# A change to a kernel

A Trainium2 kernel in Tile. Each change is traced through the code before it is run; then its result is given, and at the end why.

## The inputs

From the reference program:

~~~python
D_MODEL = 1024
BATCH = 1
SEQ = 1024
DEPTH = 2
NORM_EPS = 1e-6
GDN_HEADS = 4
GDN_HEAD_DIM = 128
GDN_WIDTH = GDN_HEADS * GDN_HEAD_DIM
GDN_CHUNK = 64
CONV_WIDTH = 4
GDN_COLS = 4 * GDN_WIDTH + 2 * GDN_HEADS
RWKV_HEADS = 8
RWKV_HEAD_DIM = 64
RWKV_WIDTH = RWKV_HEADS * RWKV_HEAD_DIM
DECAY_LORA = 64
AAA_LORA = 64
GATE_LORA = 128
RWKV_COLS = 3 * RWKV_WIDTH + DECAY_LORA + AAA_LORA + GATE_LORA
RWKV_GN_EPS = 64e-5
MIX_WIDTH = GDN_WIDTH + RWKV_WIDTH
LRU_WIDTH = D_MODEL
LRU_BLOCKS = 4
LRU_BLOCK = LRU_WIDTH // LRU_BLOCKS
LRU_C = 8.0
D_FF = -(-8 * D_MODEL // (3 * 256)) * 256
kernel_name = 'hybrid_gdn_rwkv7_rglru_block'
~~~

The reference program's inputs, by name, type and shape:

~~~text
x: float32 [1, 1024, 1024]
c: float32 [1, 1024]
norm_pre: float32 [2, 2, 1024]
norm_post: float32 [2, 2, 1024]
ada_w: float32 [2, 2, 1024, 3072]
ada_b: float32 [2, 2, 3072]
ffn_w_gate: float32 [2, 1024, 2816]
ffn_w_up: float32 [2, 1024, 2816]
ffn_w_down: float32 [2, 2816, 1024]
mix_w_in: float32 [1, 1024, 3848]
mix_w_out: float32 [1, 1024, 1024]
gdn_conv_w: float32 [1, 4, 1536]
gdn_a_log: float32 [1, 4]
gdn_dt_bias: float32 [1, 4]
gdn_norm_w: float32 [1, 128]
rwkv_mu: float32 [1, 1792]
rwkv_w0: float32 [1, 512]
rwkv_w2: float32 [1, 64, 512]
rwkv_a0: float32 [1, 512]
rwkv_a2: float32 [1, 64, 512]
rwkv_g2: float32 [1, 128, 512]
rwkv_k_k: float32 [1, 512]
rwkv_k_a: float32 [1, 512]
rwkv_r_k: float32 [1, 8, 64]
rwkv_ln_w: float32 [1, 512]
rwkv_ln_b: float32 [1, 512]
lru_w_in: float32 [1, 1024, 2048]
lru_conv_w: float32 [1, 4, 1024]
lru_conv_b: float32 [1, 1024]
lru_wa: float32 [1, 4, 256, 256]
lru_ba: float32 [1, 1024]
lru_wx: float32 [1, 4, 256, 256]
lru_bx: float32 [1, 1024]
lru_lambda: float32 [1, 1024]
lru_w_out: float32 [1, 1024, 1024]
~~~

## The kernel

This version passes the check below. Parts that the changes do not touch are left out, as marked.

~~~python
import math
from contextlib import ExitStack
from itertools import chain
import numpy as np
import concourse.bass as bass
import concourse.tile as tile
from concourse import mybir
from concourse._compat import with_exitstack
F32 = mybir.dt.float32
F32R = mybir.dt.float32r
F16 = mybir.dt.float16
BF16 = mybir.dt.bfloat16
AF = mybir.ActivationFunctionType
ALU = mybir.AluOpType
PSUM = bass.MemoryType.PSUM
DRAM = bass.MemoryType.DRAM
T, D, DFF = 1024, 1024, 2816
TH = 512
KD = D // 128
NF = DFF // 128
NORM_EPS = 1e-6
GN_EPS = 64e-5
EXPM05 = math.exp(-0.5)
MIX0 = 14
COUNTS = ((33, 24, 13), (25, 28, 25))
F_BANKS = ("mm", "mm", "es", "sb", "sa", "sa", "sa", "sb")
M_BANKS = ("mm", "mm", "es", "sa", "mm", "mm", "es", "sa")
G_TAGS = ("p",) * 6 + ("s1",) * 4 + ("cy",) * 6 + ("ar",) * 2 + ("s2",) * 2 + ("e",) * 2
NC32 = 832
G_LEVELS = 7
R_LEVELS = 6
NC16 = 128 + 64 + G_LEVELS * 128 + R_LEVELS * 64 + 512
def make_constants():
    p = np.arange(128)[:, None]
    f = np.arange(128)[None, :]
    f64 = np.arange(64)[None, :]
    q = p % 64
    ident = (p == f)
    ones = np.ones((128, 128))
    blk = (p // 64 == f // 64)
    incl = (p <= f)
    below = (p > f)
    bk = np.concatenate([q < f64, q <= f64], 1)
    i64 = (q == f64)
    reset = np.broadcast_to(np.arange(512)[None, :] % 64 != 0, (128, 512))
    parts = [ident, ones, blk, incl, below, bk, i64]
    lev = [ident, i64]
    for n in range(G_LEVELS):
        s = 1 << n
        lev.append((p // (2 * s) == f // (2 * s)) & ((p // s) % 2 == 1) & ((f // s) % 2 == 0))
    for n in range(R_LEVELS):
        s = 1 << n
        lev.append((q // (2 * s) == f64 // (2 * s)) & ((f64 // s) % 2 == 1) & ((q // s) % 2 == 0))
    return np.concatenate([np.asarray(a, np.float32) for a in parts + lev + [reset]], 1)
class Block:
    def __init__(self, ctx, tc, a, out, dbg=None):
        self.ctx, self.tc, self.nc, self.a, self.out = ctx, tc, tc.nc, a, out
        self.dbg = dbg or {}
        self.n = 0
        self.run()
    def nm(self, s):
        self.n += 1
        return f"{s}_{self.n}"
    def pool(self, name, space=None):
        if space is None:
            return self.ctx.enter_context(self.tc.tile_pool(name=name, bufs=1))
        return self.ctx.enter_context(self.tc.tile_pool(name=name, bufs=1, space=space))
    def t(self, tag, shape, dt=F32, bufs=None):
        return self.pools[tag][0].tile(list(shape), dt, name=self.nm(tag), tag=tag, bufs=bufs or self.pools[tag][1])
    def tags(self, pool, **bufs):
        for k, b in bufs.items():
            self.pools[k] = (pool, b)
    def mm(self, out, lhsT, rhs, start=True, stop=True):
        self.nc.tensor.matmul(out, lhsT=lhsT, rhs=rhs, start=start, stop=stop)
    def tr(self, out, in_, n=128):
        self.nc.tensor.transpose(out, in_, self.ident[:n, :n])
    def act(self, out, in_, func, bias=0.0, scale=1.0, accum_out=None):
        if accum_out is not None:
            return self.nc.scalar.activation(out, in_, func, bias=bias, scale=scale, accum_out=accum_out)
        return self.nc.scalar.activation(out, in_, func, bias=bias, scale=scale)
    def split(self, full, tag, eng=None):
        hi, lo = self.pair(tag)
        self.nc.vector.tensor_copy(hi, full)
        (eng or self.nc.vector).tensor_tensor(lo, full, hi, ALU.subtract)
        return hi, lo
    def rsqrt(self, ps, scale, eps_col, tag="e"):
        n = ps.shape[-1]
        s = self.t(tag, [128, n])
        self.act(s, ps, AF.Identity, bias=eps_col, scale=scale)
        y = self.t(tag, [128, n])
        self.act(y, s, AF.Abs_reciprocal_sqrt)
        q = self.t(tag, [128, n])
        self.act(q, y, AF.Square)
        self.nc.vector.scalar_tensor_tensor(s, s, -0.5, q, ALU.mult, ALU.mult)
        self.nc.vector.scalar_tensor_tensor(q, s, 1.5, y, ALU.add, ALU.mult)
        return q
    def load_w(self, w, c0, nk=KD, n=128, tag=None):
        nc = self.nc
        step = 512 // n
        out = []
        for k0 in range(0, nk, step):
            m = min(step, nk - k0)
            wf = self.t("wf", [128, step, n])[:, :m]
            nc.sync.dma_start(wf, w[k0 * 128:(k0 + m) * 128, c0:c0 + n].rearrange("(k p) c -> p k c", p=128))
            wh = self.t(tag or "wh", [128, step, n], F32R)[:, :m]
            wl = self.t(tag or "wl", [128, step, n], F32R)[:, :m]
            nc.scalar.copy(wh, wf)
            (nc.gpsimd if self.pool_lo else nc.vector).tensor_tensor(wl, wf, wh, ALU.subtract)
            out += [(wh[:, k], wl[:, k]) for k in range(m)]
        return out
    def now(self, steps):
        while True:
            try:
                next(steps)
            except StopIteration as e:
                return e.value
    def together(self, tasks):
        done = [0] * len(tasks)
        left = list(range(len(tasks)))
        out = [None] * len(tasks)
        while left:
            j = min(left, key=lambda j: done[j] / tasks[j][1])
            try:
                next(tasks[j][0])
                done[j] += 1
            except StopIteration as e:
                out[j] = e.value
                left.remove(j)
        self.counts = done
        return out
    def gemm_fm(self, ps, w, xs):
        self.now(self.gemm_steps(ps, w, xs))
    def gemm_steps(self, ps, w, xs):
        nk = len(xs)
        for k in range(nk):
            (wh, wl), (xh, xl) = w[k], xs[k]
            self.mm(ps, wh, xh, start=(k == 0), stop=False)
            self.mm(ps, wh, xl, start=False, stop=False)
            self.mm(ps, wl, xh, start=False, stop=(k == nk - 1))
            yield
    def run(self):
        nc, a = self.nc, self.a
        self.pools = {}
        self.bg = iter(())
        self.pool_lo = False
        self.c = self.pool("const")
        main = self.pool("main")
        self.tags(main, wf=2, wh=3, wl=3, ht=16, yx=9, sm1=6, ss=8, e=8, jk=1)
        psum = self.pool("psum", PSUM)
        self.tags(psum, mm=2, es=1, sa=3, sb=2)
        x1, x2, x3, mT = [self.dram(n) for n in ("x1", "x2", "x3", "mT")]
        with ExitStack() as self.ctx:
            self.tags(self.pool("start"), a0=6, k0=12, k1=1)
            self.setup_columns()
            xs = self.normed(a["x"][0], 0, True)
            hs, AB = self.first_h(xs)
            self.setup_constants()
            self.mixer_params(a["mix_w_in"][0])
        with ExitStack() as self.ctx:
            self.tags(self.pool("work"), p=12, ar=2, s1=8, h16=6, cy=12, s2=4, ch=6, sg=2, gp=4, st=2, gb=2, ad=3, egc=3,
                      **{f"S{i}": 1 for i in range(8)})
            hs, AB, late = self.mixer(a["x"][0], x1, mT, hs, AB)
            self.layers(hs, AB, x1, x2, x3, late)
    def pair(self, tag):
        if tag == "ar":
            u = self.t(tag, [128, 2, 512], F32R)
            return u[:, 0], u[:, 1]
        return self.t(tag, [128, 512], F32R), self.t(tag, [128, 512], F32R)
    def tick(self, n=1):
        for _ in range(n):
            next(self.bg, None)
    def drain(self):
        for _ in self.bg:
            pass
    def dram(self, name):
        return self.ctx.enter_context(self.tc.tile_pool(name="d" + name, bufs=1, space=DRAM)).tile([T, D], F32, name=name)
    def setup_constants(self):
        nc, a, c = self.nc, self.a, self.c
        k16 = c.tile([128, NC16], F16, name="k16")
        for j in range(0, NC16, 512):
            n = min(512, NC16 - j)
            st = self.t("k0", [128, 512])
            nc.sync.dma_start(st[:, :n], a["consts"][:, NC32 + j:NC32 + j + n])
            nc.vector.tensor_copy(k16[:, j:j + n], st[:, :n])
        self.id16 = k16[:, 0:128]
# ... lines 186 to 190 left out
    def setup_columns(self):
        nc, a, c = self.nc, self.a, self.c
        rows = lambda ap, pat, **kw: ap.rearrange(pat, **kw)
        kt = self.t("k1", [128, 384])
        nc.sync.dma_start(kt, a["consts"][:, 128:512])
        k32 = c.tile([128, 448], F32, name="k32")
        nc.sync.dma_start(k32[:, 0:128], a["consts"][:, 0:128])
        nc.sync.dma_start(k32[:, 128:448], a["consts"][:, 512:NC32])
        kr = c.tile([128, 384], F32R, name="kr")
        nc.vector.tensor_copy(kr, kt)
# ... lines 201 to 203 left out
        cc = self.t("k0", [128, 128])
        nc.sync.dma_start(cc[0:8], a["c"].rearrange("o (k p) -> (o k) p", p=128))
        pcc = self.t("mm", [128, 512])
        self.tr(pcc[:, 0:8], cc[0:8], 8)
        sc = c.tile([128, 8], F32, name="sc")
        self.act(sc, pcc[:, 0:8], AF.Silu)
        self.sc = sc
        s1 = self.t("k0", [128, 128])
        nc.scalar.dma_start(s1[0:32], rows(a["norm_pre"], "l s (k p) -> (l s k) p", p=128))
        nc.scalar.dma_start(s1[32:128], rows(a["ada_b"], "l s (k p) -> (l s k) p", p=128))
        s2 = self.t("k0", [128, 128])
# ... lines 215 to 221 left out
        for name, pat, n in spec:
            src = a[name].rearrange("o (k h) d -> (o k) (h d)", h=2) if pat is None else rows(a[name], pat, p=128)
            nc.scalar.dma_start(s2[r:r + n], src)
            off[name] = r
# ... lines 226 to 229 left out
        for name in ("lru_conv_b", "lru_ba", "lru_bx", "lru_lambda"):
            nc.scalar.dma_start(s3[r3:r3 + 8], rows(a[name], "o (k p) -> (o k) p", p=128))
            off3[name] = r3
            r3 += 8
        pc = self.t("mm", [128, 512])
        self.tr(pc[:, 0:128], s1)
        self.tr(pc[:, 128:128 + r], s2[:r], r)
        self.tr(pc[:, 256:256 + r3], s3[:r3], r3)
        cols = c.tile([128, 384], F32, name="cols")
        nc.vector.tensor_copy(cols[:, 0:128 + r], pc[:, 0:128 + r])
# ... lines 240 to 245 left out
        dv = c.tile([128, 64], F32, name="dv")
# ... lines 247 to 276 left out
    def softplus(self, x, n):
        nc = self.nc
        y = self.t("sm1", [128, n])
        self.act(y, x, AF.Abs)
        self.act(y, y, AF.Exp, scale=-1.0)
        l = self.softplus_rest(y, n)
        nc.vector.scalar_tensor_tensor(l, x, 0.0, l, ALU.max, ALU.add)
        return l
    def first_h(self, xs):
        nc = self.nc
        ab = self.c.tile([128, 32], F32, name="ab00")
        A, B = ab[:, 16:24], ab[:, 0:8]
# ... lines 289 to 303 left out
        def rest(cb):
            acc, row = sums.pop(cb)
            self.ada_sum(ab, acc, cb, 0, 0, row)
        part = lambda n: self.to_h(xs, A, B, range(4 * n, 4 * n + 4), ("mm", "sb"), True)
# ... lines 308 to 311 left out
        hs = part(0)
# ... lines 313 to 316 left out
    def ada_add(self, acc, st, k):
        nc = self.nc
        if k == 0:
            nc.vector.tensor_scalar(acc, st, self.sc[:, 0:1], 0.0, ALU.mult, ALU.add)
        else:
            nc.vector.scalar_tensor_tensor(acc, st, self.sc[:, k:k + 1], acc, ALU.mult, ALU.add)
    def ada_sum(self, ab, acc, cb, l, s, row=None):
        nc = self.nc
        nb = self.adab(l, s)
        ps = self.t("es", [128, 512])
        for m in range(4):
            self.mm(ps[:, m:m + 1], acc[:, m * 128:(m + 1) * 128], self.ones[:, 0:1], stop=row is None)
            if row is not None:
                self.mm(ps[:, m:m + 1], row[0:1, m * 128:(m + 1) * 128], self.ones[0:1, 0:1], start=False)
        nc.vector.tensor_tensor(ab[:, cb * 4:cb * 4 + 4], ps[:, 0:4], nb[:, cb * 4:cb * 4 + 4], ALU.add)
        if cb in (2, 3):
            o = 4 * cb - 8
            nc.vector.scalar_tensor_tensor(ab[:, 16 + o:20 + o], ab[:, 8 + o:12 + o], 1.0, self.pre(l, s)[:, o:o + 4], ALU.add, ALU.mult)
    def ada_steps(self, l, s, tag, blocks, res, gtag):
        nc, a = self.nc, self.a
        w = a["ada_w"][l, s]
        if 0 in blocks:
            ab = self.c.tile([128, 32], F32, name=f"ab{l}{s}")
# ... lines 340 to 364 left out
    def load_x(self, x, t, tag="yx"):
        out = []
        for j in range(2):
            u = self.t(tag, [128, 512])
            self.nc.sync.dma_start(u, x[t * 128:(t + 1) * 128, j * 512:(j + 1) * 512])
            out.append(u)
        return out
    def rstd(self, ss):
        nc = self.nc
        r = self.t("sm1", [128, 1])
        nc.vector.tensor_tensor(r, ss[:, 0:1], ss[:, 1:2], ALU.add)
        nc.vector.tensor_scalar(r, r, 1.0 / D, NORM_EPS, ALU.mult, ALU.add)
        nc.gpsimd.tensor_tensor(r, r, self.mhalf[:, 0:1], ALU.pow)
        return r
    def square_sum(self, x, col):
        self.act(self.t("jk", [128, 512], BF16), x, AF.Square, accum_out=col)
    def normed(self, x, h, by_act=False):
        nc = self.nc
        xs = []
# ... lines 384 to 395 left out
        return xs
    def to_h(self, xs, A, B, ks=range(KD), banks=("mm",), spread=False):
        nc = self.nc
        hs = []
        for k in ks:
            ps = self.t(banks[k % len(banks)], [128, 512])
            for t in range(4):
                self.tr(ps[:, t * 128:(t + 1) * 128], xs[t][k // 4][:, (k % 4) * 128:(k % 4) * 128 + 128])
            full = self.t("e", [128, 512])
            self.act(full, ps, AF.Identity, bias=B[:, k:k + 1], scale=A[:, k:k + 1])
            hs.append(self.split(full, "ht", nc.gpsimd if spread and k % 2 else None))
        return hs
    def prenorm(self, x, h, A, B):
        return self.to_h(self.normed(x, h), A, B)
    def down(self, lhs, w, h, x_in, x_out, Gb, banks, xtag="yx", last=False):
        nc = self.nc
        nk = w.shape[0] // 128
# ... lines 413 to 415 left out
        def prod(ps, g, w, t, k):
            (gh, gl), (wh, wl) = g, w
            sl = slice(t * 128, (t + 1) * 128)
            self.mm(ps, gh[:, sl], wh, start=(k == 0), stop=False)
            self.mm(ps, gh[:, sl], wl, start=False, stop=False)
            self.mm(ps, gl[:, sl], wh, start=False, stop=(k == nk - 1))
        def scaled(t, half):
            self.square_sum(ps[t], ss[t][:, half:half + 1])
            y = self.t("yx", [128, 512])
            nc.vector.tensor_tensor(y, ps[t], Gb[half], ALU.mult)
            ys[t][half] = y
        def finish(t):
            r = self.rstd(ss[t])
            xt = xs[t] if xs else self.load_x(x_in, 4 * h + t)
            for j in range(2):
                nc.vector.scalar_tensor_tensor(xt[j], ys[t][j], r, xt[j], ALU.mult, ALU.add)
                nc.sync.dma_start(x_out[(4 * h + t) * 128:(4 * h + t + 1) * 128, j * 512:(j + 1) * 512], xt[j])
        for half in range(2):
# ... lines 434 to 456 left out
    def ffn(self, l, h, hs):
        nc, a = self.nc, self.a
        gs = []
        for f in range(NF):
# ... lines 461 to 466 left out
            nc.vector.tensor_tensor(g, pu, g, ALU.mult)
            gs.append(self.split(g, G_TAGS[f]))
            self.tick()
        return gs, a["ffn_w_down"][l]
    def lru(self, h, hs):
        nc, a = self.nc, self.a
        tt, stt, ts = nc.vector.tensor_tensor, nc.vector.scalar_tensor_tensor, nc.vector.tensor_scalar
        w = a["lru_w_in"][0]
        col = self.col
        E = lambda: self.t("e", [128, 512])
        if h == 0:
# ... lines 478 to 480 left out
            self.cp = self.c.tile([128, 32], F32, name="cp")
# ... lines 482 to 485 left out
            self.carry = self.c.tile([128, 8], F32, name="carry")
        def branch(b):
            out = []
            for m in (2 * b, 2 * b + 1):
                ps = self.now(self.proj(w, 1024 + 128 * m, hs))
                cv = self.with_tail(ps, m, h)
                y = self.conv(ps, cv, lambda j: col["lru_conv_w"][:, 8 * j + m:8 * j + m + 1], col["lru_conv_b"][:, m:m + 1], "cy")
                out.append((y, self.split(y, "s1")))
            return out
        ys = []
        nxt = branch(0)
        for b in range(4):
            xb, xp = zip(*nxt)
            if b < 3:
                nxt = branch(b + 1)
            ms = (2 * b, 2 * b + 1)
            rs, gs = [], []
            for i, m in enumerate(ms):
                for out, wn, o2 in ((rs, "lru_wa", 16), (gs, "lru_wx", 24)):
                    ps = self.t("sa", [128, 512])
                    self.gemm_fm(ps, self.load_w(a[wn][0, b], 128 * i, 2), xp)
                    o = E()
                    self.act(o, ps, AF.Tanh, scale=0.5, bias=self.cp[:, o2 + m:o2 + m + 1])
                    out.append(o)
            zs = []
            for i, m in enumerate(ms):
                z = self.t("cy", [128, 512])
                ps = self.now(self.proj(w, 128 * m, hs))
                self.act(z, ps, AF.Square, scale=0.044715 ** 0.5)
                stt(z, z, 1.0, ps, ALU.add, ALU.mult)
                self.act(z, z, AF.Tanh, scale=(2 / math.pi) ** 0.5)
                stt(z, z, 1.0, ps, ALU.add, ALU.mult)
                zs.append(z)
            for i, m in enumerate(ms):
                stt(xb[i], gs[i], 1.0, xb[i], ALU.add, ALU.mult)
                self.act(gs[i], rs[i], AF.Exp, scale=self.cp[:, m:m + 1], bias=self.cp[:, m:m + 1])
                self.act(rs[i], rs[i], AF.Tanh, scale=self.cp[:, 8 + m:9 + m], bias=self.cp[:, 8 + m:9 + m])
            for r, g in zip(rs, gs):
                stt(r, g, 1.0, r, ALU.add, ALU.mult)
                stt(g, r, 2.0, r, ALU.add, ALU.mult)
                self.act(g, g, AF.Sqrt, scale=-1.0)
            for i, m in enumerate(ms):
                r, g = rs[i], gs[i]
                stt(xb[i], xb[i], 0.5, g, ALU.mult, ALU.mult)
                ts(r, r, 1.0, 0.0, ALU.add, ALU.add)
                nc.vector.tensor_tensor_scan(g, r, xb[i], 0.0 if h == 0 else self.carry[:, m:m + 1], ALU.mult, ALU.add)
                if h == 0:
                    nc.vector.tensor_copy(self.carry[:, m:m + 1], g[:, 511:512])
                stt(g, g, 0.5, zs[i], ALU.mult, ALU.mult)
                ys.append(self.split(g, "p" if m < 6 else "ar"))
        return ys, a["lru_w_out"][0]
    def layers(self, hs, AB, x1, x2, x3, late):
        out = self.out[0]
        subs = [(lambda h, hs: self.ffn(0, h, hs), x1, x2), (self.lru, x2, x3), (lambda h, hs: self.ffn(1, h, hs), x3, out)]
        ids = [(0, 1), (1, 0), (1, 1)]
        res = [dict() for _ in subs]
        for n, (body, x_in, x_out) in enumerate(subs):
            if n == 0:
                self.bg = chain(self.ada_steps(0, 1, "ad", (4, 5), res[0], "st"), self.ada_steps(1, 0, "ad", range(6), res[1], "gb"))
            else:
                self.bg = self.ada_steps(*ids[n + 1], "ad", range(6), res[n + 1], "st") if n + 1 < len(subs) else iter(())
            for h in range(2):
                self.pool_lo = n == 1
                gs, wd = body(h, hs)
                self.pool_lo = False
                if h == 0:
                    late()
                    hs = self.prenorm(x_in, 1, *AB)
                elif n + 1 < len(subs):
                    self.drain()
                    AB = res[n + 1]["A"], res[n + 1]["B"]
                    hs = self.prenorm(x_out, 0, *AB)
                self.down(lambda k: gs[k], wd, h, x_in, x_out, res[n]["G"], F_BANKS if n or h else F_BANKS[4:] + F_BANKS[:4],
                          "p", n + 1 == len(subs) and h == 1)
                late = lambda: None
    def mixer(self, x, x_out, mT, hs, AB):
        nc, a, c = self.nc, self.a, self.c
        w = a["mix_w_in"][0]
        self.tails = c.tile([128, 26, 3], F32, name="tails")
        r0, r1 = {}, {}
        self.bg = chain(self.ada_steps(0, 0, "ad", (4, 5), r0, "gb"), self.ada_steps(0, 1, "ad", range(4), r1, None))
        self.S = {}
        self.pool_lo = True
        groups = [(h, i) for h in range(2) for i in (0, 4, 1, 5, 2, 6, 3, 7)]
        one, two = {}, {}
        half = {}
        def inputs(n, hs):
            h, i = groups[n]
            if i == 0:
                if h:
                    hs = self.prenorm(x, h, *AB)
                self.hs = hs
                half["sc"] = self.gdn_scalars(hs)
                yield
            if i < 4:
                return (yield from self.gdn(w, hs, half["sc"], i, h))
            if i == 4:
                half["lora"] = yield from self.rwkv_lora(w, hs, h)
            return (yield from self.rwkv(w, hs, *half["lora"], i - 4, h))
        def second(n, steps):
            h, i = groups[n]
            o = yield from steps
            nc.sync.dma_start(mT[i * 128:(i + 1) * 128, h * 512:(h + 1) * 512], o)
            if "o" in self.dbg:
                nc.sync.dma_start(self.dbg["o"][i * 128:(i + 1) * 128, h * 512:(h + 1) * 512], o)
        self.hs = hs
        for n in range(len(groups) + 2):
            if n == len(groups):
                hs = self.prenorm(x_out, 0, *AB)
            if n == MIX0:
                self.drain()
                self.mix_out(0, x, x_out, mT, r0["G"], M_BANKS)
                AB = r1["A"], r1["B"]
            tasks, kinds = [], []
            if n >= 2:
                kind = groups[n - 2][1] >= 4
                tasks.append((second(n - 2, two.pop(n - 2)()), COUNTS[kind][2]))
                kinds.append(2)
            if 1 <= n <= len(groups):
                kind = groups[n - 1][1] >= 4
                tasks.append((one.pop(n - 1)(), COUNTS[kind][1]))
                kinds.append(1)
            if n < len(groups):
                kind = groups[n][1] >= 4
                tasks.append((inputs(n, self.hs), COUNTS[kind][0]))
                kinds.append(0)
            for kind, res in zip(kinds, self.together(tasks)):
                if kind == 1:
                    two[n - 1] = res
                elif kind == 0:
                    one[n] = res
            if "counts" in self.dbg:
                print(n, kinds, self.counts)
        self.pool_lo = False
        return hs, AB, lambda: self.mix_out(1, x, x_out, mT, r0["G"], F_BANKS)
    def mix_out(self, h, x, x_out, mT, Gb, banks):
        nc = self.nc
        def lhs(k):
            u = self.t("e", [128, 512])
            nc.sync.dma_start(u, mT[k * 128:(k + 1) * 128, h * 512:(h + 1) * 512])
            return self.split(u, "p" if h == 0 else "ht")
        self.down(lhs, self.a["mix_w_out"][0], h, x, x_out, Gb, banks)
    def mixer_params(self, w):
        nc, a, c = self.nc, self.a, self.c
        g2 = c.tile([128, 512], F32, name="g2")
        nc.sync.dma_start(g2, a["rwkv_g2"][0])
        w2a2 = c.tile([128, 512], F32, name="w2a2")
        nc.sync.dma_start(w2a2[0:64], a["rwkv_w2"][0])
        nc.sync.dma_start(w2a2[64:128], a["rwkv_a2"][0])
        wab = c.tile([128, KD, 8], F32, name="wab")
        nc.sync.dma_start(wab, w[:, 2048:2056].rearrange("(k p) c -> p k c", p=128))
        wabr = c.tile([128, 2, KD, 8], F32R, name="wabr")
        nc.vector.tensor_copy(wabr[:, 0], wab)
        nc.vector.tensor_tensor(wabr[:, 1], wab, wabr[:, 0], ALU.subtract)
        hd = c.tile([128, 16], F32, name="hd")
        nc.sync.dma_start(hd[:, 0:4], a["gdn_a_log"][0].partition_broadcast(128))
        nc.sync.dma_start(hd[:, 4:8], a["gdn_dt_bias"][0].partition_broadcast(128))
        self.act(hd[:, 8:12], hd[:, 0:4], AF.Exp)
        self.g2, self.w2a2, self.wabr, self.hd = g2, w2a2, wabr, hd
    def with_tail(self, ps, idx, h):
        nc = self.nc
        cv = self.t("e", [128, 515])
        if h == 0:
            nc.vector.memset(cv[:, 0:3], 0.0)
        else:
            nc.vector.tensor_copy(cv[:, 0:3], self.tails[:, idx, :])
        self.act(cv[:, 3:515], ps, AF.Copy)
        if h == 0:
            nc.vector.tensor_copy(self.tails[:, idx, :], cv[:, 512:515])
        return cv
    def proj(self, w, c0, hs):
        ps = self.t("mm", [128, 512])
        yield from self.gemm_steps(ps, self.load_w(w, c0), hs)
        self.tick()
        return ps
    def conv(self, ps, cv, wcol, bias=0.0, tag="e"):
        nc = self.nc
        y = self.t(tag, [128, 512])
        self.act(y, ps, AF.Identity, scale=wcol(3), bias=bias)
        for j in range(3):
            nc.vector.scalar_tensor_tensor(y, cv[:, j:j + 512], wcol(j), y, ALU.mult, ALU.add)
        return y
    def head_sum(self, x, mat, scale=1.0, tag="e", bank="es", more=None):
        q = self.t(tag, [128, 512])
        self.act(q, x, AF.Square, scale=scale)
        if more is not None:
            self.nc.gpsimd.tensor_tensor(q, q, more, ALU.add)
        ps = self.t(bank, [128, 512])
        self.mm(ps, mat, q)
        return ps
    def gdn_scalars(self, hs):
        nc = self.nc
        ps = self.t("mm", [128, 512])
        wh, wl = self.wabr[:, 0], self.wabr[:, 1]
        for k in range(KD):
            self.mm(ps[0:8], wh[:, k], hs[k][0], start=(k == 0), stop=False)
            self.mm(ps[0:8], wh[:, k], hs[k][1], start=False, stop=False)
            self.mm(ps[0:8], wl[:, k], hs[k][0], start=False, stop=(k == KD - 1))
        ab = self.t("e", [128, 512])
        nc.vector.tensor_copy(ab[0:8], ps[0:8])
        pt = self.t("es", [128, 512])
        for t in range(4):
            self.tr(pt[:, t * 8:t * 8 + 8], ab[0:8, t * 128:(t + 1) * 128], 8)
        o = self.t("sg", [128, 8, 16])
        x = o[:, 0, :]
        v = lambda r: r.rearrange("p (t h) -> p t h", h=4)
        pv = pt[:, 0:32].rearrange("p (t c) -> p t c", c=8)
        bc = lambda r: r.unsqueeze(1).to_broadcast([128, 4, 4])
        nc.vector.tensor_tensor(v(x), pv[:, :, 0:4], bc(self.hd[:, 4:8]), ALU.add)
        self.act(v(o[:, 1, :]), pv[:, :, 4:8], AF.Tanh, scale=0.5)
        sp = self.softplus(x, 16)
        nc.vector.scalar_tensor_tensor(v(x), v(sp), -1.0, bc(self.hd[:, 8:12]), ALU.mult, ALU.mult)
        nc.vector.tensor_scalar(o[:, 1, :], o[:, 1, :], 0.5, 0.5, ALU.mult, ALU.add)
        pg = self.t("es", [128, 512])
        self.mm(pg[:, 0:16], self.incl, x)
        self.mm(pg[:, 16:32], self.below, x)
        self.mm(pg[:, 32:48], self.ones, x)
        self.act(o[:, 2:5, :].rearrange("p a b -> p (a b)"), pg[:, 0:48], AF.Exp)
        nc.vector.scalar_tensor_tensor(o[:, 5, :], o[:, 1, :], -1.0, o[:, 2, :], ALU.mult, ALU.mult)
        nc.vector.tensor_scalar(o[:, 6, :], o[:, 1, :], 0.5, 0.0, ALU.mult, ALU.add)
        self.gp = [self.t("gp", [128, 16], F32R) for _ in range(2)]
        nc.vector.tensor_copy(self.gp[0], x)
        nc.vector.tensor_tensor(self.gp[1], x, self.gp[0], ALU.subtract)
        return o
    def gdn(self, w, hs, sc, i, h):
        q = yield from self.gdn_inputs(w, hs, i, h)
        gp = self.gp
        def first():
            c = yield from self.gdn_first(q, sc, gp, i)
            return lambda: self.gdn_second(q, sc, c, i, h)
        return first
    def gdn_inputs(self, w, hs, i, h):
        nc = self.nc
        out = []
        for n in range(3):
            ps = (yield from self.proj(w, 512 * n + 128 * i, hs))
            idx = 4 * n + i
            cv = self.with_tail(ps, idx, h)
# ... lines 724 to 744 left out
    def inverse(self, im, lev, nlev, first, one16, one32, prod, shape, tags):
        nc = self.nc
        pv = lambda ps: ps.rearrange("p (c n) -> p c n", n=shape[2])
        X = Z = None
        for n in range(nlev):
# ... lines 750 to 753 left out
            if n == 0:
                prod(pw, lv, None)
                yield
                X = self.t("h16", shape, F16)
                nc.vector.tensor_tensor(X, one16, pv(pw), ALU.subtract)
                Z = self.t("h16", shape, F16)
# ... lines 760 to 763 left out
            Y = self.t("h16", shape, F16)
            nc.vector.tensor_tensor(Y, one16, pv(pw), ALU.subtract)
            px = self.t("sa", [128, 512])
            prod(px, Z, Y)
            pz = self.t("sa", [128, 512])
            prod(pz, Y, Z)
            yield
            X = self.t(tags[0] if last else "h16", shape, F32 if last else F16)
            Z = self.t(tags[1] if last else "h16", shape, F32 if last else F16)
            nc.scalar.copy(X, pv(px))
            nc.vector.tensor_copy(Z, pv(pz))
        pr = self.t("sa", [128, 512])
        prod(pr, im, X)
        yield
        R = self.t("s1", shape)
        nc.vector.tensor_tensor(R, one32, pv(pr), ALU.subtract)
        return X, Z, R
    def gdn_first(self, q, sc, gp, i):
        nc = self.nc
        qT, kT, vT, zT = q
        S4 = [128, 4, 128]
        tl = lambda x, t: x[:, t * 128:(t + 1) * 128]
        fl = lambda x: x.rearrange("p t n -> p (t n)")
        pv = lambda ps: ps.rearrange("p (t n) -> p t n", n=128)
        bc = lambda x: x.unsqueeze(1).to_broadcast(S4)
        s = lambda row, t: sc[:, row, 4 * t + i:4 * t + i + 1]
        bank = lambda: self.t("sa", [128, 512])
        gm = self.t("s1", S4)
        for t in range(4):
# ... lines 793 to 800 left out
        for t in range(4):
            self.mm(tl(pp, t), tl(kT, t), tl(kT, t))
        yield
        for t in range(4):
            nc.vector.scalar_tensor_tensor(e[:, t], tl(pp, t), s(1, t), e[:, t], ALU.mult, ALU.mult)
        im = self.t("s1", S4)
        nc.gpsimd.tensor_tensor(im, e, bc(self.ident), ALU.add)
        def prod(ps, x, y):
            for t in range(4):
                self.mm(tl(ps, t), x[:, t], self.id16 if y is None else y[:, t])
        Z, X, R = yield from self.inverse(im, self.glev, G_LEVELS, e, bc(self.id16), bc(self.ident), prod, S4, ("cy", "s1"))
        pz = bank()
# ... lines 813 to 816 left out
        for t in range(4):
            self.mm(tl(pet, t), gm[:, t], self.incl)
        yield
        et = self.t("cy", S4)
        self.act(et, pv(pet), AF.Exp)
        nc.vector.tensor_tensor(et, et, bc(self.incl), ALU.mult)
        pb = bank()
        for t in range(4):
            for j in range(2):
                self.mm(tl(pb, t), gp[j][:, 4 * t + i:4 * t + i + 1].to_broadcast([128, 128]), self.inclr, start=(j == 0), stop=(j == 1))
        yield
        qe = self.t("cy", S4)
        self.act(qe, pv(pb), AF.Exp)
        nc.vector.tensor_tensor(qe, qe, pv(qT), ALU.mult)
        pq = bank()
        for t in range(4):
            self.mm(tl(pq, t), tl(kT, t), tl(qT, t))
        yield
        nc.vector.tensor_tensor(et, pv(pq), et, ALU.mult)
        pk = bank()
        for t in range(4):
            self.tr(tl(pk, t), tl(kT, t))
        yield
        kd = self.t("cy", S4)
        for t in range(4):
            self.act(kd[:, t], tl(pk, t), AF.Copy, scale=s(3, t))
        pvv = bank()
        for t in range(4):
            self.tr(tl(pvv, t), tl(vT, t))
        yield
        bv = self.t("cy", S4)
        for t in range(4):
            self.act(bv[:, t], tl(pvv, t), AF.Copy, scale=s(6, t))
        return Z, et, qe, kd, bv
    def gdn_second(self, q, sc, carry, i, h):
        nc = self.nc
        qT, kT, vT, zT = q
        Z, et, qe, kd, bv = carry
        tl = lambda x, t: x[:, t * 128:(t + 1) * 128]
        s = lambda row, t: sc[:, row, 4 * t + i:4 * t + i + 1]
        o = self.t("s2", [128, 512])
        if h == 0:
            S = self.t(f"S{i}", [128, 128])
            nc.vector.memset(S, 0.0)
            self.S[i] = S
        for t in range(4):
            S = self.S[i]
            pc = self.t("sb", [128, 512])
            self.mm(pc[:, 0:128], tl(kT, t), S)
            yield
            rhs = self.t("ch", [128, 128])
            nc.vector.scalar_tensor_tensor(rhs, pc[:, 0:128], s(5, t), bv[:, t], ALU.mult, ALU.add)
            self.mm(pc[:, 128:256], Z[:, t], rhs)
            yield
            vn = self.t("ch", [128, 128])
            nc.vector.tensor_copy(vn, pc[:, 128:256])
            po = self.t("sb", [128, 512])
            self.mm(po[:, 0:128], kd[:, t], vn)
            self.mm(po[:, 128:256], S, qe[:, t], stop=False)
            self.mm(po[:, 128:256], vn, et[:, t], start=False)
            nc.vector.scalar_tensor_tensor(S, S, s(4, t), po[:, 0:128], ALU.mult, ALU.add)
            self.act(tl(o, t), po[:, 128:256], AF.Copy)
            yield
        qq = self.t("s2", [128, 512])
        self.act(qq, qT, AF.Square, scale=128 * NORM_EPS ** 0.5)
        ss = self.head_sum(o, self.ones, 1.0, "s2", "sb", qq)
        r = self.rsqrt(ss, 1.0 / 128, self.eps[512 * NORM_EPS ** 2], "s2")
        nc.vector.tensor_tensor(o, o, r, ALU.mult)
        nc.vector.tensor_tensor(o, o, zT, ALU.mult)
        return o
    def shifted(self, ps, idx, j, h, tag):
        nc = self.nc
        cv = self.with_tail(ps, idx, h)
        y = self.t(tag, [128, 512])
        self.act(y, ps, AF.Identity, scale=self.omu[:, j:j + 1])
        nc.vector.scalar_tensor_tensor(y, cv[:, 2:514], self.col["rwkv_mu"][:, j:j + 1], y, ALU.mult, ALU.add)
        return y
    def rwkv_lora(self, w, hs, h):
        nc = self.nc
        wdad = self.shifted((yield from self.proj(w, 2056 + 1536, hs)), 24, 12, h, "st")
        self.act(wdad[0:64], wdad[0:64], AF.Tanh)
        sgd = self.shifted((yield from self.proj(w, 2056 + 1664, hs)), 25, 13, h, "st")
        self.act(sgd, sgd, AF.Tanh, scale=0.5)
        nc.vector.tensor_scalar(sgd, sgd, 0.5, 0.5, ALU.mult, ALU.add)
        return sgd, wdad
    def rwkv_inputs(self, w, hs, sgd, wdad, p, h):
        nc = self.nc
        tt, stt, ts = nc.vector.tensor_tensor, nc.vector.scalar_tensor_tensor, nc.vector.tensor_scalar
        cl = lambda c: c[:, p:p + 1]
        sl = slice(p * 128, (p + 1) * 128)
        c8 = lambda x: x.rearrange("p (c n) -> p c n", n=64)
        E = lambda: self.t("e", [128, 512])
# ... lines 909 to 917 left out
        G = E()
# ... lines 919 to 922 left out
        self.act(G, G, AF.Exp, scale=-1.0)
        egc = self.t("egc", [128, 8])
        nc.vector.tensor_copy(egc, eg[:, :, 64])
        k = self.shifted((yield from self.proj(w, 2056 + 512 + 128 * p, hs)), 12 + 4 + p, 4 + p, h, "e")
        ss = self.head_sum(k, self.blk, cl(self.col["rwkv_k_k"]))
        rn = self.rsqrt(ss, 1.0, self.eps[NORM_EPS])
        stt(rn, k, cl(self.col["rwkv_k_k"]), rn, ALU.mult, ALU.mult)
        ar = self.t("ar", [128, 8, 2, 64])
        tt(ar[:, :, 0, :], c8(rn), eg[:, :, 0:64], ALU.mult)
        kf = E()
        ts(kf, ta, cl(self.hka), cl(self.oka), ALU.mult, ALU.add)
# ... lines 934 to 939 left out
        tt(kt, k, G, ALU.mult)
        r = self.shifted((yield from self.proj(w, 2056 + 128 * p, hs)), 12 + p, p, h, "e")
        tt(ar[:, :, 1, :], c8(r), eg[:, :, 1:65], ALU.mult)
        stt(r, r, cl(self.col["rwkv_r_k"]), k, ALU.mult, ALU.mult)
        pb = self.t("es", [128, 512])
        self.mm(pb, self.blk, r)
        v = self.shifted((yield from self.proj(w, 2056 + 1024 + 128 * p, hs)), 12 + 8 + p, 8 + p, h, "p")
        bo = self.t("p", [128, 512])
        tt(bo, pb, v, ALU.mult)
        return ar, bt, kt, v, bo, egc
    def rwkv(self, w, hs, sgd, wdad, p, h):
        q = yield from self.rwkv_inputs(w, hs, sgd, wdad, p, h)
        def first():
            c = yield from self.rwkv_first(q)
            return lambda: self.rwkv_second(q, c, sgd, p, h)
        return first
    def rwkv_first(self, q):
        nc = self.nc
        ar, bt, kt, v, bo, egc = q
        S8 = [128, 8, 64]
        c8 = lambda x: x.rearrange("p (c n) -> p c n", n=64)
        bc = lambda x: x.unsqueeze(1).to_broadcast(S8)
        hh = [slice(0, 64), slice(64, 128)]
        bank = lambda: self.t("sa", [128, 512])
        def each(ps, f, g, n=64):
            for c in range(8):
                for j in hh:
                    self.mm(ps[j, c * n:c * n + n], f(j, c), g(j, c))
        def masked(x, tags):
            lo, hi = self.t(tags[0], S8), self.t(tags[1], S8)
            for c0 in (0, 4):
                ps = bank()
                for c in range(4):
                    for j in hh:
                        self.mm(ps[j, c * 128:c * 128 + 128], x[j, (c0 + c) * 64:(c0 + c) * 64 + 64], ar[j, c0 + c])
                yield
                pv = ps.rearrange("p (c n) -> p c n", n=128)
# ... lines 977 to 980 left out
        def turned(x, tag):
            ps = bank()
            each(ps, lambda j, c: x[j, c * 64:c * 64 + 64], lambda j, c: self.ident[j, j])
            yield
            y = self.t(tag, S8)
            nc.scalar.copy(y, c8(ps))
            return y
        ab, abq = yield from masked(bt, ("s1", "cy"))
        im = self.t("s1", S8)
        nc.gpsimd.tensor_tensor(im, ab, bc(self.i64), ALU.add)
        def prod(ps, x, y):
            each(ps, lambda j, c: x[j, c], (lambda j, c: self.i64h[j]) if y is None else (lambda j, c: y[j, c]))
        X, Z, R = yield from self.inverse(im, self.rlev, R_LEVELS, ab, bc(self.i64h), bc(self.i64), prod, S8, ("s1", "cy"))
        pz = bank()
        prod(pz, R, Z)
        yield
        nc.vector.tensor_tensor(Z, Z, c8(pz), ALU.add)
        vtk = yield from turned(v, "s1")
        ktk = yield from turned(kt, "s1")
        ak, akq = yield from masked(kt, ("s1", "s1"))
        pu = bank()
        each(pu, lambda j, c: ak[j, c], lambda j, c: vtk[j, c])
# ... lines 1003 to 1005 left out
        py = bank()
# ... lines 1007 to 1013 left out
        kv = self.t("cy", S8)
        nc.vector.tensor_tensor(kv, c8(pk), egc.unsqueeze(2).to_broadcast(S8), ALU.mult)
        btk = yield from turned(bt, "cy")
        return Z, abq, btk, u, yv, kv
    def rwkv_second(self, q, carry, sgd, p, h):
        nc = self.nc
        ar, bt, kt, v, bo, egc = q
        Z, abq, btk, u, yv, kv = carry
        stt = nc.vector.scalar_tensor_tensor
        hh = [slice(0, 64), slice(64, 128)]
        yT = self.t("s2", [128, 512])
        key = 4 + p
        if h == 0:
            S = self.t(f"S{key}", [128, 64])
            nc.vector.memset(S, 0.0)
            self.S[key] = S
        for c in range(8):
            S = self.S[key]
            cs = slice(c * 64, c * 64 + 64)
            pc = self.t("sb", [128, 512])
            for j in hh:
                self.mm(pc[j, 0:64], ar[j, c, 0], S[j])
            yield
            se = self.t("ch", [128, 64])
            stt(se, S, egc[:, c:c + 1], kv[:, c], ALU.mult, ALU.add)
            rhs = self.t("ch", [128, 64])
            nc.vector.tensor_tensor(rhs, pc[:, 0:64], u[:, c], ALU.add)
            for j in hh:
                self.mm(pc[j, 64:128], Z[j, c], rhs[j])
            yield
            sa = self.t("ch", [128, 64])
            nc.vector.tensor_scalar(sa, pc[:, 64:128], -1.0, 0.0, ALU.mult, ALU.add)
            po = self.t("sb", [128, 512])
            for j in hh:
                self.mm(po[j, 0:64], btk[j, c], sa[j])
            for j in hh:
                self.mm(po[j, 64:128], S[j], ar[j, c, 1], stop=False)
            for j in hh:
                self.mm(po[j, 64:128], sa[j], abq[j, c], start=False)
            stt(S, po[:, 0:64], egc[:, c:c + 1], se, ALU.mult, ALU.add)
            self.act(yT[:, cs], po[:, 64:128], AF.Copy)
            yield
        nc.vector.tensor_tensor(yT, yT, yv.rearrange("p c n -> p (c n)"), ALU.add)
        pm = self.t("sb", [128, 512])
        self.mm(pm, self.blk, yT)
        stt(yT, pm, -1.0 / 64, yT, ALU.mult, ALU.add)
        ss = self.head_sum(yT, self.blk, 1.0, "s2", "sb")
        rs = self.rsqrt(ss, 1.0 / 64, self.eps[GN_EPS], "s2")
        nc.vector.tensor_tensor(yT, yT, rs, ALU.mult)
        cl = lambda n: self.col[n][:, p:p + 1]
        nc.vector.tensor_scalar(yT, yT, cl("rwkv_ln_w"), cl("rwkv_ln_b"), ALU.mult, ALU.add)
        nc.vector.tensor_tensor(yT, yT, bo, ALU.add)
        pg = self.t("sb", [128, 512])
        self.mm(pg, self.g2[:, p * 128:(p + 1) * 128], sgd)
        nc.vector.tensor_tensor(yT, pg, yT, ALU.mult)
        return yT
INS = ["x", "c", "norm_pre", "norm_post", "ada_w", "ada_b", "ffn_w_gate", "ffn_w_up", "ffn_w_down",
       "mix_w_in", "mix_w_out", "gdn_conv_w", "gdn_a_log", "gdn_dt_bias", "gdn_norm_w",
       "rwkv_mu", "rwkv_w0", "rwkv_w2", "rwkv_a0", "rwkv_a2", "rwkv_g2", "rwkv_k_k", "rwkv_k_a",
       "rwkv_r_k", "rwkv_ln_w", "rwkv_ln_b", "lru_w_in", "lru_conv_w", "lru_conv_b", "lru_wa", "lru_ba",
       "lru_wx", "lru_bx", "lru_lambda", "lru_w_out"]
@with_exitstack
def block_kernel(ctx, tc, ins, out, dbg=None):
    Block(ctx, tc, ins, out, dbg)
_INS = INS
_OUTS = [((1, T, D), "float32")]
def kernel(**inputs):
    import concourse.bacc as bacc
    from concourse.bass_utils import run_bass_kernel_spmd
    nc = bacc.Bacc("TRN2", target_bir_lowering=False, num_devices=1)
    arrays, aps = {}, {}
    for name in INS + ["consts"]:
        arr = np.ascontiguousarray(make_constants() if name == "consts" else inputs[name])
        arrays[f"in_{name}_dram"] = arr
        aps[name] = nc.dram_tensor(f"in_{name}_dram", arr.shape, mybir.dt.from_np(arr.dtype), kind="ExternalInput").ap()
    out = nc.dram_tensor("out_0_dram", (1, T, D), F32, kind="ExternalOutput").ap()
# ... lines 1090 to 1094 left out
~~~

## The check

Each version is built for the chip and then run in the instruction-level simulator with its race detector on. The run must end, and the outputs must be finite and agree with the reference within bounds. A version can fail by a data race, a semaphore race, a deadlock, NaN or inf, wrong values, a read of memory that it has not written, or a refusal by the build. The simulator fills memory that was never written with NaN and refuses most reads of bytes that still belong to an earlier tile. Tile gives a tile its slot at its first write; tiles of one tag take their slots in the order in which the code first writes them, while other ready work may be reordered; a deadlock over slots is found when the kernel is built. The race detector takes semaphore waits and drains, with what follows from them, as order. Queue order serves between TensorE's matmuls and transposes, except in the row-tile case below; on another engine it does not order a compute instruction's write after an earlier compute instruction's read, whatever the distance. It also counts as data races, when nothing orders them, two engines on one PSUM bank and 32-partition quadrant, reads included; two matmuls from different row tiles of one tiling mode into one bank and quadrant; and two Pool instructions in which different Q7 cores both read or both write the same 16 partitions, the cores being counted from each operand's start partition. A wait on an engine's compute instruction covers its earlier compute instructions. Most reads of SBUF or PSUM bytes last written under another tensor's name are refused, padding included.

## Change 1, to the kernel above

~~~diff
--- before.py
+++ after.py
@@ -23,6 +23,8 @@
 EXPM05 = math.exp(-0.5)
 MIX0 = 14
 COUNTS = ((33, 24, 13), (25, 28, 25))
+PARTS = ((0, 1), (1, 1.5), (2.5, 1.5))
+PRE = -0.5
 F_BANKS = ("mm", "mm", "es", "sb", "sa", "sa", "sa", "sb")
 M_BANKS = ("mm", "mm", "es", "sa", "mm", "mm", "es", "sa")
 G_TAGS = ("p",) * 6 + ("s1",) * 4 + ("cy",) * 6 + ("ar",) * 2 + ("s2",) * 2 + ("e",) * 2
@@ -114,20 +116,13 @@
                 next(steps)
             except StopIteration as e:
                 return e.value
-    def together(self, tasks):
-        done = [0] * len(tasks)
-        left = list(range(len(tasks)))
-        out = [None] * len(tasks)
-        while left:
-            j = min(left, key=lambda j: done[j] / tasks[j][1])
+    def part(self, kind, steps):
+        while True:
             try:
-                next(tasks[j][0])
-                done[j] += 1
+                next(steps)
             except StopIteration as e:
-                out[j] = e.value
-                left.remove(j)
-        self.counts = done
-        return out
+                return e.value
+            yield kind
     def gemm_fm(self, ps, w, xs):
         self.now(self.gemm_steps(ps, w, xs))
     def gemm_steps(self, ps, w, xs):
@@ -567,55 +562,49 @@
         self.S = {}
         self.pool_lo = True
         groups = [(h, i) for h in range(2) for i in (0, 4, 1, 5, 2, 6, 3, 7)]
-        one, two = {}, {}
         half = {}
-        def inputs(n, hs):
+        state = {}
+        def unit(n):
             h, i = groups[n]
             if i == 0:
-                if h:
-                    hs = self.prenorm(x, h, *AB)
-                self.hs = hs
-                half["sc"] = self.gdn_scalars(hs)
-                yield
+                self.hs = self.prenorm(x, h, *AB) if h else hs
+                half["sc"] = self.gdn_scalars(self.hs)
+                yield 0
             if i < 4:
-                return (yield from self.gdn(w, hs, half["sc"], i, h))
-            if i == 4:
-                half["lora"] = yield from self.rwkv_lora(w, hs, h)
-            return (yield from self.rwkv(w, hs, *half["lora"], i - 4, h))
-        def second(n, steps):
-            h, i = groups[n]
-            o = yield from steps
+                steps = self.gdn(w, self.hs, half["sc"], i, h)
+            else:
+                if i == 4:
+                    half["lora"] = yield from self.part(0, self.rwkv_lora(w, self.hs, h))
+                steps = self.rwkv(w, self.hs, *half["lora"], i - 4, h)
+            first = yield from self.part(0, steps)
+            second = yield from self.part(1, first())
+            o = yield from self.part(2, second())
             nc.sync.dma_start(mT[i * 128:(i + 1) * 128, h * 512:(h + 1) * 512], o)
-            if "o" in self.dbg:
-                nc.sync.dma_start(self.dbg["o"][i * 128:(i + 1) * 128, h * 512:(h + 1) * 512], o)
-        self.hs = hs
-        for n in range(len(groups) + 2):
-            if n == len(groups):
-                hs = self.prenorm(x_out, 0, *AB)
-            if n == MIX0:
+        units = [unit(n) for n in range(len(groups))]
+        at = [(float(n), 0, 0) for n in range(len(groups))]
+        left = set(range(len(groups)))
+        mixed = False
+        while left:
+            n = min((n for n in left if at[n][1] or not any(m in left and not at[m][1] for m in range(n))), key=lambda n: (at[n][0], n))
+            tau, kind, count = at[n]
+            if not mixed and tau >= MIX0:
+                mixed = True
                 self.drain()
                 self.mix_out(0, x, x_out, mT, r0["G"], M_BANKS)
-                AB = r1["A"], r1["B"]
-            tasks, kinds = [], []
-            if n >= 2:
-                kind = groups[n - 2][1] >= 4
-                tasks.append((second(n - 2, two.pop(n - 2)()), COUNTS[kind][2]))
-                kinds.append(2)
-            if 1 <= n <= len(groups):
-                kind = groups[n - 1][1] >= 4
-                tasks.append((one.pop(n - 1)(), COUNTS[kind][1]))
-                kinds.append(1)
-            if n < len(groups):
-                kind = groups[n][1] >= 4
-                tasks.append((inputs(n, self.hs), COUNTS[kind][0]))
-                kinds.append(0)
-            for kind, res in zip(kinds, self.together(tasks)):
-                if kind == 1:
-                    two[n - 1] = res
-                elif kind == 0:
-                    one[n] = res
-            if "counts" in self.dbg:
-                print(n, kinds, self.counts)
+                out_AB = r1["A"], r1["B"]
+                out_hs = None
+            if mixed and out_hs is None and tau >= len(groups) + PRE:
+                out_hs = self.prenorm(x_out, 0, *out_AB)
+            try:
+                k = next(units[n])
+            except StopIteration:
+                left.remove(n)
+                continue
+            count = count + 1 if k == kind else 0
+            gdn = groups[n][1] < 4
+            begin, span = PARTS[k]
+            at[n] = (n + begin + span * count / COUNTS[not gdn][k], k, count)
+        hs, AB = out_hs, out_AB
         self.pool_lo = False
         return hs, AB, lambda: self.mix_out(1, x, x_out, mT, r0["G"], F_BANKS)
     def mix_out(self, h, x, x_out, mT, Gb, banks):
@@ -870,12 +859,11 @@
             yield
             vn = self.t("ch", [128, 128])
             nc.vector.tensor_copy(vn, pc[:, 128:256])
-            po = self.t("sb", [128, 512])
-            self.mm(po[:, 0:128], kd[:, t], vn)
-            self.mm(po[:, 128:256], S, qe[:, t], stop=False)
-            self.mm(po[:, 128:256], vn, et[:, t], start=False)
-            nc.vector.scalar_tensor_tensor(S, S, s(4, t), po[:, 0:128], ALU.mult, ALU.add)
-            self.act(tl(o, t), po[:, 128:256], AF.Copy)
+            self.mm(pc[:, 256:384], kd[:, t], vn)
+            self.mm(pc[:, 384:512], S, qe[:, t], stop=False)
+            self.mm(pc[:, 384:512], vn, et[:, t], start=False)
+            nc.vector.scalar_tensor_tensor(S, S, s(4, t), pc[:, 256:384], ALU.mult, ALU.add)
+            self.act(tl(o, t), pc[:, 384:512], AF.Copy)
             yield
         qq = self.t("s2", [128, 512])
         self.act(qq, qT, AF.Square, scale=128 * NORM_EPS ** 0.5)
@@ -1043,15 +1031,14 @@
             yield
             sa = self.t("ch", [128, 64])
             nc.vector.tensor_scalar(sa, pc[:, 64:128], -1.0, 0.0, ALU.mult, ALU.add)
-            po = self.t("sb", [128, 512])
             for j in hh:
-                self.mm(po[j, 0:64], btk[j, c], sa[j])
+                self.mm(pc[j, 128:192], btk[j, c], sa[j])
             for j in hh:
-                self.mm(po[j, 64:128], S[j], ar[j, c, 1], stop=False)
+                self.mm(pc[j, 192:256], S[j], ar[j, c, 1], stop=False)
             for j in hh:
-                self.mm(po[j, 64:128], sa[j], abq[j, c], start=False)
-            stt(S, po[:, 0:64], egc[:, c:c + 1], se, ALU.mult, ALU.add)
-            self.act(yT[:, cs], po[:, 64:128], AF.Copy)
+                self.mm(pc[j, 192:256], sa[j], abq[j, c], start=False)
+            stt(S, pc[:, 128:192], egc[:, c:c + 1], se, ALU.mult, ALU.add)
+            self.act(yT[:, cs], pc[:, 192:256], AF.Copy)
             yield
         nc.vector.tensor_tensor(yT, yT, yv.rearrange("p c n -> p (c n)"), ALU.add)
         pm = self.t("sb", [128, 512])
~~~

### Trace

1. The hunks, in order.
- `PARTS` and `PRE` are new constants: kind 0 spans n..n+1, kind 1 spans n+1..n+2.5, kind 2 spans n+2.5..n+4.
- `together` is replaced by `part`, which yields a kind for every inner step.
- The `mixer` loop becomes 16 generators, `unit(n)`, chosen by smallest time `at[n][0]`. `mix_out` comes at tau >= 14 and the out `prenorm` at tau >= 15.5. No pool size changes: `s2=4`, `ch=6`, `cy=12`, `p=12`, `ht=16`, `e=8`, PSUM `sb=2`.
- `gdn_second`: `po` goes away; its products land in `pc[:, 256:384]` and `pc[:, 384:512]`.
- `rwkv_second`: `po` goes away; its products land in `pc[j, 128:192]` and `pc[j, 192:256]`.

2. Is the packed `pc` bank sound? In `gdn_second` the columns 0:128, 128:256, 256:384 and 384:512 are disjoint, 512 fp32 in all, one 2 KiB bank. Three products start and stop alone. The fourth starts with `S, qe` and is followed directly by `vn, et` with `start=False`. The Trainium skill's PSUM page says that a starting matmul clears the bank's written-bits but keeps data, so earlier finished columns stay readable. No start falls between the last two in code, and no other unit uses this tile. Numerically sound.

3. `rwkv_second`: columns 0:64, 64:128, 128:192, 192:256. Operands in `hh[0]` sit at partitions 0-63 and write partitions 0-63; `hh[1]` uses 64-127. The row tiles therefore write different quadrants. In each half, `S[j]` starts columns 192:256 and `sa[j]` adds to them; the intervening start is for the other half and clears only its own quadrants. Closed by the slices `pc[j, ...]`.

4. Are two `sb` slots enough for two seconds at once? Each holds one `pc` over three steps. At a tail the unit's own `pc` is finished, so `pm`, `ss` or `pg` can take that slot while the other unit keeps its own. Each tail tile is read before the next is needed. No cycle is seen from `sb` alone.

5. Closures: `AB` is reassigned only after the loop, so `prenorm(x, h, *AB)` for h = 1 sees the old value. `out_hs` is set to None at MIX0 before it is tested, and `mixed and` guards the earlier reads. `second()` is the lambda returned by `first()`, so the generator arrives when kind 2 begins. State `S` is separate per head.

6. How many seconds are in flight? Kind 2 lasts 1.5 while units start 1 apart, so unit n+1 begins its second at n+3.5, before unit n ends near n+4. Formerly one second ran at a time. For unit 0 (gdn), 3 yields x 4 trips = 12 yields. The first kind-2 yield sets count 0, time 2.5; the twelfth sets count 11, time 2.5 + 1.5*11/13 = 3.77. The tail of unit 0 is issued at 3.77.

7. Unit 1 (rwkv): its first kind-2 yield gives time 3.5, the second gives 3.5 + 1.5/25 = 3.56. The third step, run at 3.56, contains `self.act(yT[:, cs], pc[:, 192:256], AF.Copy)`, the first write of its `s2` tile. Could unit 1 be late out of kind 1? Its time there is 2 + 1.5*count/28; passing 3.77 takes a count above 33. Parts of `rwkv_first`, `masked` and `inverse` are left out. The visible yields, with two per masked call and about two per inverse level, stay below 28, the constant, so lateness is not indicated. Thus `yT` of unit 1 takes a slot in code order before the tail of unit 0.

8. Now the tail of unit 0, tag `s2`, four slots. Held: `o` of unit 0, and `yT` of unit 1. Next `qq` takes the third and the `q` of `head_sum` the fourth. The Pool add into `q` frees `qq`; the matmul by `self.ones` frees `q`. Then `rsqrt(..., "s2")`: `s` takes one freed slot and `y` the other. Then `self.act(q, y, AF.Square)` needs a fifth tile.

9. Can any of the four be released?
- `s` is read by `scalar_tensor_tensor(s, s, -0.5, q, ...)`, after `q`.
- `y` is read by `scalar_tensor_tensor(q, s, 1.5, y, ...)`, after `q`.
- `o` of unit 0 is read by `tensor_tensor(o, o, r, ALU.mult)`, where r is this `q`.
- `yT` of unit 1 lives until its DMA to `mT`, which follows its own `head_sum` and `rsqrt` on tag `s2`. Those tiles are first written later in code, and the tag keeps code order, so they stand behind the blocked `q`.
All four wait on the fifth: a slot cycle. In the earlier loop only `o` plus `s, y, q` were live, exactly four.

10. Does the pattern need unit 0 specially? For an rwkv tail, 24 yields give n+2.5+1.5*23/25 = n+3.88, while the following gdn unit writes its `o` at n+3.5+1.5/13 = n+3.62. Live: `yT`, `o`, `s`, `y`, then `q`. The same five tiles against four slots, for every neighbouring pair.

11. `out_hs = self.prenorm(x_out, 0, ...)` at tau 15.5: is unit 15 done with `self.hs`? Its kind 0 runs from 15 to 16, so about half of its projections still follow. `ht` has 16 slots, eight pairs, all held by `self.hs`. The new `ht` tiles wait for those projections, while the `full` tiles of `to_h` fill what is left of `e=8`. Later inputs need `e` through `with_tail`. This is a second likely slot cycle of the same kind, later in code.

12. `ch`: the gdn second uses two and the rwkv second three per trip, each read within the trip; six slots can suffice. `egc=3`: rwkv units are two apart and live four, so about three at the edge, no certain fault. `cy` and `p` cannot be totalled, because `gdn_inputs`, `rwkv_inputs` and `rwkv_first` are partly left out.

13. Weighing: the PSUM repacking stays sound. The scheduling puts two seconds side by side over an unchanged `s2=4`, which needs five live tiles, at the very first overlap. Reordering of other ready work cannot help, since the four holders all depend on the fifth. The forecast is a deadlock over slots found at the build, with the `ht`/`e` cycle as a second, later instance.

Verdict before the run: it deadlocks (chance of passing: 4 in 100).

### Result

The version deadlocked.

~~~text
DeadlockException: Deadlock detected!
Tile s2_525_2391 (needed by I-2392, InstActivation from kernel.py::82) is waiting for a slot of tag 's2' of pool 'work' (bufs=4); all of that tag's slots are held by s2_283_1193, s2_440_2083, s2_523_2387, s2_524_2389.
Tile sb_684_3273 (needed by I-3274, InstMatmult from kernel.py::76) is waiting for a slot of tag 'sb' of pool 'psum' (bufs=2); all of that tag's slots are held by sb_601_2795, sb_672_3186.
Tile p_831_3873 (needed by I-3874, InstActivation from kernel.py::82) is waiting for a slot of tag 'p' of pool 'work' (bufs=12); all of that tag's slots are held by p_155_710, p_293_1238, p_324_1419, p_353_1626, p_406_1936, p_541_2467, p_584_2707, p_627_2969, p_664_3168, p_697_3345, p_756_3582, p_757_3584.
Tile cy_834_3879 (needed by I-3899, InstTensorTensor from kernel.py::966) is waiting for a slot of tag 'cy' of pool 'work' (bufs=12); all of that tag's slots are held by cy_532_2425, cy_543_2470, cy_560_2551, cy_567_2602, cy_592_2725, cy_598_2787, cy_654_3104, cy_716_3395, cy_721_3430, cy_724_3457, cy_730_3490, cy_823_3834.
Tile ad_1461_6868 (needed by I-6871, InstTensorScalarPtr from kernel.py::315) is waiting for a slot of tag 'ad' of pool 'work' (bufs=3); all of that tag's slots are held by ad_1033_4956, ad_1462_6869, ad_659_3153.
Tile sa_850_3940 (needed by I-3941, InstMatmult from kernel.py::76) is waiting for a slot of tag 'sa' of pool 'psum' (bufs=3); all of that tag's slots are held by sa_835_3880, sa_837_3893, sa_838_3900.
Tile es_917_4376 (needed by I-4377, InstMatmult from kernel.py::76) is waiting for a slot of tag 'es' of pool 'psum' (bufs=1); all of that tag's slots are held by es_792_3716.
Tile mm_952_4571 (needed by I-4584, InstMatmult from kernel.py::76) is waiting for a slot of tag 'mm' of pool 'psum' (bufs=2); all of that tag's slots are held by mm_793_3718, mm_921_4387.
[cut]
~~~

## Why change 1 failed

Another version passed the same check. Against the failing version:

~~~diff
--- before.py
+++ after.py
@@ -23,8 +23,8 @@
 EXPM05 = math.exp(-0.5)
 MIX0 = 14
 COUNTS = ((33, 24, 13), (25, 28, 25))
-PARTS = ((0, 1), (1, 1.5), (2.5, 1.5))
-PRE = -0.5
+PARTS = ((0, 1), (1, 1), (2, 1))
+PRE = 0
 F_BANKS = ("mm", "mm", "es", "sb", "sa", "sa", "sa", "sb")
 M_BANKS = ("mm", "mm", "es", "sa", "mm", "mm", "es", "sa")
 G_TAGS = ("p",) * 6 + ("s1",) * 4 + ("cy",) * 6 + ("ar",) * 2 + ("s2",) * 2 + ("e",) * 2
@@ -593,7 +593,7 @@
                 self.mix_out(0, x, x_out, mT, r0["G"], M_BANKS)
                 out_AB = r1["A"], r1["B"]
                 out_hs = None
-            if mixed and out_hs is None and tau >= len(groups) + PRE:
+            if mixed and out_hs is None and tau >= len(groups) + PRE and all(at[m][1] for m in left):
                 out_hs = self.prenorm(x_out, 0, *out_AB)
             try:
                 k = next(units[n])
~~~

The message stops at `s2_525_2391`, needed by an activation, with `s2_523_2387` and `s2_524_2389` among the holders. Three consecutive tiles fit `s`, `y`, `q` in `rsqrt(..., "s2")`. The two earlier holders, `s2_283_1193` and `s2_440_2083`, are likely `o` of unit 0 and `yT` of unit 1.

The cause is `PARTS = ((0, 1), (1, 1.5), (2.5, 1.5))`. Unit 0 issues its tail at 2.5 + 1.5·11/13 = 3.77. Unit 1 issues its third second-phase step, with the first write of `yT`, at 3.5 + 1.5/25 = 3.56. Five `s2` tiles are then live over `s2=4`. `s`, `y` and `o` wait on `q`. `yT` is freed only after its own tail, whose `s2` tiles come later in code and so queue behind `q`. The rule, that one tag's tiles are first written in code order, comes from the stated check; the holders come from the message. The other listed waits are likely downstream.

The earlier loop was protected by `together`, which finished one second phase before the next began: `o`, `s`, `y`, `q`, exactly four.

The repair's `PARTS = ((0, 1), (1, 1), (2, 1))` puts the tails at n+2.85 (GDN) or n+2.92 (RWKV), before the next unit's write at n+3.04 or later. That cures the overlap.

On a chip. The build stops while the instructions are being ordered, so no program exists and nothing reaches a chip.

The trace in hindsight. Steps 6 to 9 decided it: the times 3.77 and 3.56, the limit of about 33 yields, and the five tiles over four slots recount correctly, and the message shows a tag `s2` wait with that `s`, `y`, `q` pattern.

Step 7 rested partly on left-out yields of `rwkv_first` and `inverse`; the two older holders in the message likely settle that unit 1 was not late.

Step 11 named a second cycle, `ht` against `e`. The printed part of the message names neither tag, so it stays not run. The passing version does not have it: `PRE = 0` and `all(at[m][1] for m in left)` delay that `prenorm` until no unit is still in its inputs. Step 12's `cy` and `p` sums stayed open.

To carry over. When a rescheduling lets two instances of one phase overlap, compute when each first writes a tile of a shared tag, and count the tiles live at the tail of the earlier one against that tag's `bufs`.
